# A change to a kernel

A Trainium2 kernel in raw Bass. Each change is traced through the code before it is run; then its result is given, and at the end why.

## The inputs

From the reference program:

~~~python
D_MODEL = 1024
BATCH = 1
SEQ = 256
DEPTH = 2
CTX_LEN = 256
GRID_W = 64
EPS = 1e-6
MLA_HEADS = 4
MLA_Q_RANK = 256
MLA_KV_RANK = 128
MLA_NOPE = 64
MLA_ROPE = 32
MLA_V = 64
ROPE_BASE = 10000.0
Q_BLOCK = 128
NA_HEADS = 4
NA_DIM = 64
NA_KR = 8
NA_KC = 16
ML_HEADS = 4
ML_QK = 64
ML_V = 128
ML_CHUNK = 128
N_EXPERTS = 16
D_EXPERT = 1024
EC_FACTOR = 2
MLA_W = MLA_HEADS * MLA_V
NA_W = NA_HEADS * NA_DIM
ML_W = ML_HEADS * ML_V
IN_SIZES = (MLA_Q_RANK, MLA_KV_RANK, MLA_ROPE,
            NA_W, NA_W, NA_W,
            ML_HEADS * ML_QK, ML_HEADS * ML_QK, ML_W, ML_W, 4 * ML_HEADS,
            3 * D_MODEL)
D_IN = sum(IN_SIZES)
kernel_name = 'hybrid_mla_natten_mlstm_ecmoe_diffusion'
_drawn_inputs = setup_inputs
def setup_inputs(seed: int = 0) -> dict:
    key = jax.random.key(seed)
    ks = iter(jax.random.split(key, 32))
    nrm = lambda shape, scale: jax.random.normal(next(ks), shape, jnp.float32) * scale
    L, D = DEPTH, D_MODEL
    f_bias = jnp.linspace(3.0, 6.0, ML_HEADS)
    gate_base = jnp.concatenate([jnp.zeros(ML_HEADS), f_bias, jnp.zeros(ML_HEADS), f_bias])
    return {
        'x': nrm((BATCH, SEQ, D), 1.0),
        'c': nrm((BATCH, D), 1.0),
        'ctx': nrm((BATCH, CTX_LEN, D), 1.0),
        'c_ctx': nrm((D,), 1.0),
        'w_mod': nrm((L, D, 6 * D), 0.5 * D ** -0.5),
        'b_mod': nrm((L, 6 * D), 0.02),
        'g_pre1': 1.0 + nrm((L, D), 0.02),
        'g_post1': 1.0 + nrm((L, D), 0.02),
        'g_pre2': 1.0 + nrm((L, D), 0.02),
        'g_post2': 1.0 + nrm((L, D), 0.02),
        'w_in': nrm((L, D, D_IN), D ** -0.5),
        'g_q': 1.0 + nrm((L, MLA_Q_RANK), 0.02),
        'g_kv': 1.0 + nrm((L, MLA_KV_RANK), 0.02),
        'w_uq': nrm((L, MLA_Q_RANK, MLA_HEADS, MLA_NOPE + MLA_ROPE), MLA_Q_RANK ** -0.5),
        'w_ukv': nrm((L, MLA_KV_RANK, MLA_HEADS, MLA_NOPE + MLA_V), MLA_KV_RANK ** -0.5),
        'rpb': nrm((L, NA_HEADS, 2 * NA_KR - 1, 2 * NA_KC - 1), 0.1),
        'b_ml_gates': gate_base + nrm((L, 4 * ML_HEADS), 0.1),
        'g_ml': 1.0 + nrm((L, ML_W), 0.02),
        'w_br_mla': nrm((L, MLA_W, D), MLA_W ** -0.5),
        'w_br_na': nrm((L, NA_W, D), NA_W ** -0.5),
        'w_br_ml': nrm((L, ML_W, D), ML_W ** -0.5),
        'w_out': nrm((L, D, D), D ** -0.5),
        'w_router': nrm((L, D, N_EXPERTS), D ** -0.5),
        'w_e1': nrm((L, N_EXPERTS, D, D_EXPERT), D ** -0.5),
        'w_e3': nrm((L, N_EXPERTS, D, D_EXPERT), D ** -0.5),
        'w_e2': nrm((L, N_EXPERTS, D_EXPERT, D), D_EXPERT ** -0.5),
    }
def setup_inputs(seed=0):
    import zlib
    import numpy as np
    out = dict(_drawn_inputs(seed))
    spreads = {}
    factors = {'g_post2': 3.091, 'g_q': 7.716, 'g_kv': 2.715, 'rpb': 5.281}
    for name, (base, spread) in spreads.items():
        noise = np.random.default_rng([zlib.crc32(name.encode()), seed]).standard_normal(out[name].shape)
        drawn = base * np.exp(spread * noise) if base else spread * noise
        out[name] = jnp.asarray(drawn.astype(out[name].dtype))
    for name, factor in factors.items():
        out[name] = (out[name] * factor).astype(out[name].dtype)
    return out
~~~

## The kernel

This version passes the check below. Parts that the changes do not touch are left out, as marked.

~~~python
from contextlib import ExitStack
import numpy as np
import concourse.bass as bass
from concourse import mybir
F32 = mybir.dt.float32
ALU = mybir.AluOpType
ACT = mybir.ActivationFunctionType
AX = mybir.AxisListType
P = 128
D = 1024
KD = D // P
CTX = 256
SEQ = 256
T = CTX + SEQ
EPS = 1e-6
NEG = -1e30
GRID_W = 64
HEADS = 4
Q_RANK = 256
NOPE = 64
ROPE = 32
QK = NOPE + ROPE
NA_KR, NA_KC = 8, 16
RPB_R, RPB_C = 2 * NA_KR - 1, 2 * NA_KC - 1
ML_V = 128
N_EXP = 16
CAP = 32
GROUP = P // CAP
SLOTS = 8
SLOT = 2048
BLK = SLOT // KD
# ... lines 32 to 44 left out
class Layer:
    def __init__(self, n):
        self.n = n
        self.streams = [0, 1] if n == 0 else [1]
        self.chunks = [2 * s + c for s in self.streams for c in range(2)]
        self.t0 = self.chunks[0] * P
        self.tq = slice(self.t0, T)
        self.nt = len(self.chunks)
        self.ns = len(self.streams)
# ... lines 54 to 56 left out
        self.M = CAP * self.ns
        self.NT = P // self.M
        self.NW = D // self.NT
# ... lines 60 to 74 stand in the diff
def before(name, l):
    return LAYER0[name] * l
def mod_steps(step):
# ... lines 78 to 120 left out
def pj_index(l, name):
    return l * len(PROJECTIONS) + PROJECTIONS.index(name)
GROUPS = N_EXP // GROUP
# ... lines 124 to 136 left out
def backbone(nc, x, c, ctx, c_ctx, w_mod, b_mod, g_pre1, g_post1, g_pre2, g_post2, w_in, g_q, g_kv, w_uq, w_ukv,
             rpb, b_ml_gates, g_ml, w_br_mla, w_br_na, w_br_ml, w_out, w_router, w_e1, w_e3, w_e2, rope, out):
    with ExitStack() as stack:
# ... lines 140 to 142 left out
        def sem(name):
            if name not in sems:
                sems[name] = stack.enter_context(nc.semaphore(name))
            return sems[name]
        layers = [Layer(0), Layer(1)]
        X = sb("X", 4, D)
# ... lines 149 to 154 left out
        ones = sb("ones", P)
# ... lines 156 to 159 left out
        iota = sb("iota", CAP)
        wuq = sb("wuq", 2, HEADS, QK + ROPE)
        wukv = sb("wukv", 2, HEADS * 64)
        wrt = sb("wrt", KD, 2 * N_EXP)
        sum4 = sb("sum4", N_EXP)
# ... lines 165 to 169 left out
        modT = sb("modT", 2, 3, 4, 4, 2)
# ... lines 171 to 173 left out
        stat = sb("stat", 64)
# ... lines 175 to 177 left out
        def view(at, *dims):
            n = int(np.prod(dims))
            assert at + n <= ARENA, (at, dims)
            v = arena[:, at:at + n]
            if len(dims) == 1:
                return v
            names = "abcde"[:len(dims)]
            return v.rearrange(f"p ({' '.join(names)}) -> p {' '.join(names)}",
                               **{k: d for k, d in zip(names, dims)})
# ... lines 187 to 221 left out
        merged = view(8192, KD, T)
        sg_m = [view(12288 + 512 * b, T) for b in range(3)]
        tmp_m = view(20480, T)
# ... lines 225 to 235 stand in the diff
        sgh = view(18432, 512)
        hid = view(18944, 512)
        hidT = view(19456, 512)
        G2 = view(19968, 2, D)
        tmp2 = view(9216, D)
        junk2 = view(8192, D)
        aff = view(22016, 4, N_EXP)
        lg = view(22080, 4, N_EXP)
        affT = view(22144, SEQ)
        lgT = view(22400, T)
        wk = [view(22400 + 256 * b, SEQ) for b in range(2)]
        GT = view(22400, 2, SEQ)
# ... lines 248 to 253 stand in the diff
            return modT[:, l, vec // 2, k % 4, 2 * (vec % 2) + k // 4, s:s + 1]
        SH1, SC1, GT1, SH2, SC2, GT2 = range(6)
        def w_slot(n):
# ... lines 257 to 262 left out
        def _(sp):
# ... lines 264 to 269 left out
            for s, src in ((1, x), (0, ctx)):
                sp.dma_start(X[:, 2 * s:2 * s + 2, :], src.rearrange("a (c p) d -> p (a c) d", p=P)).then_inc(sem("x_loaded"), 16)
# ... lines 272 to 275 left out
            for l in range(2):
                n = BASE[l]
                for kind, lw, *a in weight_loads(l):
                    if kind == "branch":
# ... lines 280 to 284 left out
                        cols = slice(jp * BLK, (jp + 1) * BLK)
# ... lines 286 to 304 left out
                sp.wait_ge(sem("x_post2"), before("x_post2", 1) + s + 1)
# ... lines 306 to 308 left out
        def _(pool):
            done = [0]
            def own(ins):
                done[0] += 1
                ins.then_inc(sem("pool_own"), 1)
                pool.wait_ge(sem("pool_own"), done[0])
            def params(l):
                if l:
                    pool.wait_ge(sem("attn_score"), 1)
                pool.dma_start(mgw[:, :, :], w_in[l, :, C_MG:C_BG].rearrange("(k p) n -> p k n", p=P))\
                    .then_inc(sem("params_mg"), 16)
            def params_mla(l):
                for k in range(2):
                    pool.dma_start(wuq[:, k, :, 0:QK], w_uq[l, k * P:(k + 1) * P, :, :]).then_inc(sem("params"), 16)
                for part in range(2):
                    pool.dma_start(wukv[:, part, :].rearrange("p (h e) -> p h e", h=HEADS),
                                   w_ukv[l, :, :, 64 * part:64 * part + 64]).then_inc(sem("params"), 16)
# ... lines 326 to 329 left out
                    pool.wait_ge(sem("mod_row"), o)
# ... lines 331 to 383 left out
            def router_load(l):
                for q in range(4):
                    pool.dma_start(wrt[:, 2 * q:2 * q + 2, 0:N_EXP],
                                   w_router[l, 2 * q * P:2 * (q + 1) * P, :].rearrange("(p k) n -> p k n", k=2))\
                        .then_inc(sem("router_loaded"), 16)
            def gates_weights(l):
                if l:
                    pool.wait_ge(sem("x_post2"), 4)
# ... lines 392 to 399 left out
                pool.wait_ge(sem("params"), before("params", l) + 64)
# ... lines 401 to 406 left out
                pool.wait_ge(sem("n1_tr"), before("n1_tr", l) + KD)
                pool.memset(mv1[:, :, :, ML_V:ML_V + 1], 1.0).then_inc(sem("v_ones"), 1)
                pool.wait_ge(sem("v_ones"), before("v_ones", l) + 1)
            def rel_bias(l):
                pool.wait_ge(sem("mlstm_out"), before("mlstm_out", l) + HEADS)
                for r in range(2):
                    for h in range(HEADS):
                        at = ((l * HEADS + h) * RPB_R + NA_KR - 1 - 2 - r) * RPB_C + NA_KC - GRID_W
# ... lines 415 to 425 left out
                pool.nop().then_inc(sem("rel_ready"), 1)
            mod_rows_wait()
            for l in range(2):
                for f in range(2):
                    for d in range(2):
                        p0 = 64 * f + 32 * d
                        at = (2 * d + f) * HEADS
# ... lines 433 to 436 left out
            params_mla(0)
            mod_rows(1)
            rope_weights(0)
            router_load(0)
# ... lines 441 to 463 stand in the diff
                    v_ones(1)
                    rel_bias(1)
        @block.tensor
        def _(pe):
# ... lines 468 to 473 left out
            def transpose(o, i, n):
                return pe.transpose(o, i, ident[0:n, 0:n])
            def mod_product(o, k):
                w = next_slot()
                for j in range(4):
                    mm = pe.matmul(ps[32 * j:32 * j + 32, 6, :], cT[:, k, :], w[:, 512 * j:512 * j + 512],
                                   start=k == 0, stop=k == KD - 1, skip_group_check=True)
                mm.then_inc(used, 1)
# ... lines 482 to 485 left out
                        pe.wait_ge(sem("mod_row"), o)
# ... lines 487 to 490 left out
            def mod_turn(o):
                l, g = MOD_GROUPS[o]
                src = mod_tmp[:, :] if g == 0 else gate_rows[:, 2 * l + g - 1, :]
                pe.wait_ge(sem("mod_row"), o + 1)
                if o:
                    pe.wait_ge(sem("mod_col"), o)
                for b in range(4):
                    cols = slice(128 * b, 128 * b + 128) if g == 0 else paired(b)
                    mm = transpose(ps[:, 7, 128 * b:128 * b + 128], src[:, cols], P)
                mm.then_inc(sem("mod_tr"), 1)
            def norm_turn(l, which, src, chunks):
# ... lines 502 to 515 left out
                pe.wait_ge(sem("n1_xn"), 4)
# ... lines 517 to 522 left out
                    mm.then_inc(sem("n1_tr"), 1)
# ... lines 524 to 536 left out
                mm.then_inc(sem("proj_ready"), 1)
# ... lines 538 to 546 left out
            for l, L in enumerate(layers):
# ... lines 548 to 573 left out
                    pe.wait_ge(sem("n1_lat"), before("n1_lat", l) + k + 1)
                    pe.wait_ge(sem("n1_ctx"), before("n1_ctx", l) + k + 1)
                    mm = pe.matmul(ps[:, PROJECTION_BANK[i], :], wg_[:, k, :], hT[:, k, :], start=k == 0, stop=k == KD - 1)
                mm.then_inc(sem("proj_ready"), 1)
# ... lines 578 to 667 left out
                mm.then_inc(sem("proj_ready"), 1)
# ... lines 669 to 734 left out
                            mm.then_inc(sem("proj_ready"), 1)
# ... lines 736 to 779 left out
                def spread_gate(which):
# ... lines 781 to 785 left out
                                pe.wait_ge(sem("g1_taken"), before("g1_taken", l) + g - 1)
# ... lines 787 to 792 left out
                for t in L.chunks:
                    for nb in range(D // BLK):
                        if o >= 6:
                            pe.wait_ge(sem("wo_taken"), before("wo_taken", l) + o - 5)
# ... lines 797 to 803 left out
                    if t == L.chunks[0]:
                        if l == 0:
                            mod_turn(3)
                        pe.wait_ge(sem("mod_col"), 6 if l else 4)
# ... lines 808 to 834 stand in the diff
                    mm = transpose(ps[0:R, 2, c2 * P:(c2 + 1) * P],
# ... lines 836 to 864 stand in the diff
                        pe.wait_ge(sem("xs_ctx"), before("xs_ctx", l) + last)
# ... lines 866 to 872 stand in the diff
                    pe.wait_ge(sem("gt_ready"), before("gt_ready", l) + g + 1)
                    pe.wait_ge(sem("ya_added"), before("ya_added", l) + 1 + NB_ * g)
                    for o in range(NB_):
                        si, c2, half = o // 4, (o // 2) % 2, o % 2
# ... lines 877 to 880 left out
                def expert_in(e, m):
                    for q in range(4):
                        if e % GROUP == 0 and m == 0:
                            x_at = 2 * (e // GROUP) + q // 2 + 1
                            pe.wait_ge(sem("xs_lat"), before("xs_lat", l) + x_at)
                            if L.ns == 2:
                                pe.wait_ge(sem("xs_ctx"), before("xs_ctx", l) + x_at)
                        w = next_slot().rearrange("p (k n) -> p k n", k=2)
                        if q == 0 and e:
                            if m == 0:
                                pe.wait_ge(sem("silu"), before("silu", l) + e)
# ... lines 892 to 904 left out
                def expert_out(e):
# ... lines 906 to 908 left out
                    for q in range(4):
                        w = next_slot().rearrange("p (k n) -> p k n", k=2)
                        for k in range(2):
                            kk = 2 * q + k
                            lhs = hidT[:, (kk % nb) * P + (kk // nb) * M:(kk % nb) * P + (kk // nb) * M + M]
                            for j in range(NT):
                                mm = pe.matmul(ps[M * j:M * j + M, 3, 0:NW], lhs,
# ... lines 916 to 922 stand in the diff
                        expert_in(e, 0)
# ... lines 924 to 935 stand in the diff
                        expert_out(e - 1)
                scatter(GROUPS - 1)
                if l == 0:
                    pe.wait_ge(sem("ya_added"), 8 * GROUPS + 1)
        @block.scalar
        def _(act):
            done = [0]
            def own(ins):
                done[0] += 1
                ins.then_inc(sem("act_own"), 1)
                act.wait_ge(sem("act_own"), done[0])
            def copy(o, i):
                return act.activation(o, i, ACT.Copy)
            def rstd(o, i, n):
                own(act.activation(o, i, ACT.Ln, bias=eps_t[:, 0:1], scale=1.0 / n))
                return act.activation(o, o, ACT.Exp, scale=-0.5)
            def exp_ln():
                act.preload_act_table_set("natural_log_exp_and_others")
            def mod_cols(o):
                l, g = MOD_GROUPS[o]
                act.wait_ge(sem("mod_tr"), o + 1)
                src = ps[:, 7, :].rearrange("p (b j r) -> p b j r", b=4, r=32)[:, :, :, 0:2]
                copy(modT[:, l, g, :, :, :], src).then_inc(sem("mod_col"), 1)
            def norm_stat(which, t, junk):
                own(act.activation(junk, X[:, t, :], ACT.Square, accum_out=stat[:, t:t + 1]))
                rstd(stat[:, t:t + 1], stat[:, t:t + 1], D).then_inc(sem(f"n{which}_rstd"), 1)
            def norm_ctx(l, which, dst):
                n = f"n{which}"
                sc, sh = ((SC1, SH1), (SC2, SH2))[which - 1]
                for k in range(KD):
                    act.wait_ge(sem(f"{n}_tr"), before(f"{n}_tr", l) + k + 1)
                    act.activation(dst[:, k, 0:CTX], ps[:, k % 2, 0:CTX], ACT.Identity, bias=mod_col(l, sh, k, 0),
                                   scale=mod_col(l, sc, k, 0)).then_inc(sem(f"{n}_ctx"), 1)
# ... lines 969 to 973 left out
                act.wait_ge(sem("proj_ready"), i + 1)
# ... lines 975 to 988 left out
            for l, L in enumerate(layers):
# ... lines 990 to 994 left out
                        act.wait_ge(sem("x_post2"), t + 1)
# ... lines 996 to 998 left out
                        act.wait_ge(sem("n1_tr"), k + 1)
                        copy(hT[:, k, 0:CTX], ps[:, k % 2, 0:CTX]).then_inc(sem("raw_ctx"), 1)
                    mod_cols(0)
                    act.wait_ge(sem("mod_col"), 1)
# ... lines 1003 to 1006 left out
                            .then_inc(sem("n1_ctx"), 1)
# ... lines 1008 to 1104 left out
                for i in range(nu + 1):
                    if i < nu:
# ... lines 1107 to 1110 left out
                        act.activation(Pa[i % 2][:, 0:n_], ps[:, i % 2, 0:n_], ACT.Exp, bias=stat[:, 32 + i % 2:33 + i % 2],
                                       accum_out=stat[:, 34 + i % 2:35 + i % 2]).then_inc(sem("attn_exp"), 1)
# ... lines 1113 to 1119 left out
                for u in range(24):
# ... lines 1121 to 1125 left out
                    act.activation(sg_m[u % 3][:, tq], src[:, tq], ACT.Sigmoid).then_inc(sem("mg_sig"), 1)
# ... lines 1127 to 1130 left out
                def gate_rows_taken(which, G):
                    for si, s in enumerate(L.streams):
                        for half in range(2):
                            act.wait_ge(sem(f"g{which}_ready"), before(f"g{which}_ready", l) + 2 * si + half + 1)
                            copy(G[:, s, 512 * half:512 * half + 512], ps[:, gate_bank(which, 2 * si + half), :]).then_inc(sem(f"g{which}_taken"), 1)
                def post_stat(which, t, Y, junk):
                    own(act.activation(junk, Y[:, t, :], ACT.Square, accum_out=stat[:, 40 + t:41 + t]))
                    rstd(stat[:, 40 + t:41 + t], stat[:, 40 + t:41 + t], D).then_inc(sem(f"post{which}_rstd"), 1)
# ... lines 1139 to 1144 stand in the diff
                    if j == 0:
                        if l == 0:
                            mod_cols(3)
# ... lines 1148 to 1169 stand in the diff
                        if i == 0:
                            act.wait_ge(sem("gathered"), before("gathered", l) + 4 * g + 2 * b + 1)
                        ins = act.activation(XST[g % 2][:, k, :, 0:CAP],
                                             ps[:, 4 + b, i * P:(i + 1) * P].rearrange("p (e j) -> p e j", e=GROUP),
# ... lines 1174 to 1179 stand in the diff
                    if e < N_EXP:
                        act.wait_ge(used, expert_load(l, e, 0, 3) + 1)
                        if e:
                            act.wait_ge(sem("hid_ready"), before("hid_ready", l) + e)
                        act.activation(sgh[:, 0:NW], ps[:, 0, 0:NW], ACT.Silu).then_inc(sem("silu"), 1)
                    if e:
# ... lines 1186 to 1197 stand in the diff
                    post_stat(2, t, Ya, junk2)
        @block.vector
        def _(dve):
            done = [0]
            def own(ins):
                done[0] += 1
                ins.then_inc(sem("dve_own"), 1)
                dve.wait_ge(sem("dve_own"), done[0])
            def mod_row(o):
                l, g = MOD_GROUPS[o]
                dst = mod_tmp[:, :] if g == 0 else gate_rows[:, 2 * l + g - 1, :]
                dve.wait_ge(used, mod_loaded(o))
                dve.wait_ge(sem("mod_rows_ready"), o + 1)
                own(dve.tensor_tensor(dst, ps[:, 6, :], b_row[:, :], ALU.add))
                dve.scalar_tensor_tensor(out=dst, in0=dst, scalar=one_add[:, g:g + 1], in1=g_row[:, :],
                                         op0=ALU.add, op1=ALU.mult).then_inc(sem("mod_row"), 1)
            def norm_rows(l, which, j, t, dst):
                n = f"n{which}"
                dve.wait_ge(sem(f"{n}_rstd"), before(f"{n}_rstd", l) + j + 1)
                a, b = dst[:, t, :], X[:, t, :]
                if which == 2:
                    a, b = a.rearrange("p (q k i) -> p q k i", q=4, k=2), b.rearrange("p (q i k) -> p q k i", q=4, k=2)
                dve.tensor_scalar(a, b, stat[:, t:t + 1], None, ALU.mult).then_inc(sem(f"{n}_xn"), 1)
            def norm_lat(l, which, hdst):
                n = f"n{which}"
                sc, sh = ((SC1, SH1), (SC2, SH2))[which - 1]
                for k in range(KD):
                    dve.wait_ge(sem(f"{n}_tr"), before(f"{n}_tr", l) + k + 1)
                    dve.tensor_scalar(hdst[:, k, CTX:T], ps[:, 2 + k % 2, 0:SEQ], mod_col(l, sc, k, 1), mod_col(l, sh, k, 1),
                                      ALU.mult, ALU.add).then_inc(sem(f"{n}_lat"), 1)
            dve.wait_ge(sem("consts_ready"), 1)
            for l, L in enumerate(layers):
                tq, nt = L.tq, L.nt
# ... lines 1231 to 1234 left out
                        dve.wait_ge(sem("n1_tr"), k + 1)
                        dve.tensor_copy(hT[:, k, CTX:T], ps[:, 2 + k % 2, 0:SEQ]).then_inc(sem("raw_lat"), 1)
                    mod_row(0)
                    dve.wait_ge(sem("mod_col"), 1)
# ... lines 1239 to 1242 left out
                            .then_inc(sem("n1_lat"), 1)
# ... lines 1244 to 1412 left out
                def post(which, j, t, Y, G, tmp):
                    s = t // 2
                    if t % 2 == 0:
                        dve.wait_ge(sem(f"g{which}_taken"), before(f"g{which}_taken", l) + 2 * L.streams.index(s) + 2)
                    dve.wait_ge(sem(f"post{which}_rstd"), before(f"post{which}_rstd", l) + j + 1)
                    own(dve.scalar_tensor_tensor(out=tmp, in0=Y[:, t, :], scalar=stat[:, 40 + t:41 + t], in1=G[:, s, :],
# ... lines 1419 to 1441 stand in the diff
                dve.tensor_tensor(af, lgs, per_token(60), ALU.mult).then_inc(sem("aff_ready"), 1)
                dve.wait_ge(sem("affT_tr"), before("affT_tr", l) + 1)
                own(dve.tensor_copy(wk[0][0:R, :], ps[0:R, 2, 0:SEQ]))
                for r in range(CAP // 8):
                    own(dve.max(top8[0:R, :], wk[r % 2][0:R, :]))
                    own(dve.match_replace(wk[(r + 1) % 2][0:R, :], top8[0:R, :], wk[r % 2][0:R, :], -1.0))
                own(dve.tensor_scalar(msk[0:R, :], wk[0][0:R, :], 0.0, None, ALU.is_lt))
                own(dve.tensor_tensor_scan(out=affT[0:R, :], data0=ones[0:R, 0:1].to_broadcast([R, SEQ]), data1=msk[0:R, :],
                                           initial=0.0, op0=ALU.mult, op1=ALU.add))
                own(dve.tensor_tensor(csum[0:R, :], affT[0:R, :], msk[0:R, :], ALU.mult))
# ... lines 1452 to 1463 stand in the diff
                        b, i = divmod(k, 4)
                        if i == 0:
                            dve.wait_ge(sem("gathered"), before("gathered", l) + ns * (2 * g + b + 1))
                        ins = dve.tensor_scalar(XST[g % 2][:, k, :, (ns - 1) * CAP:ns * CAP],
                                                ps[:, 6 + b, i * P:(i + 1) * P].rearrange("p (e j) -> p e j", e=GROUP),
                                                mod_col(l, SC2, k, 1), mod_col(l, SH2, k, 1), ALU.mult, ALU.add)
                        if i == 3:
                            ins.then_inc(sem("xs_lat"), 1)
                def scatter_add(g):
                    for o in range(NB_):
                        si, c2, half = o // 4, (o // 2) % 2, o % 2
                        y = Ya[:, 2 * L.streams[si] + c2, half * 512:(half + 1) * 512]
                        dve.wait_ge(sem("scattered"), before("scattered", l) + g * NB_ + (o + 1))
                        dve.tensor_tensor(y, y, ps[:, 4 + o % 4, :], ALU.add).then_inc(sem("ya_added"), 1)
                dve.wait_ge(sem("ya_added"), before("ya_added", l) + 1)
# ... lines 1479 to 1484 stand in the diff
                        gathered_lat(g + 1)
                    if e < N_EXP:
                        dve.wait_ge(sem("silu"), before("silu", l) + e + 1)
                        dve.wait_ge(used, expert_load(l, e, 1, 3) + 1)
                        dve.tensor_tensor(hid[:, 0:NW], sgh[:, 0:NW], ps[:, 1, 0:NW], ALU.mult)\
                            .then_inc(sem("hid_ready"), 1)
                    if e:
                        ee = (e - 1) % GROUP
                        dve.wait_ge(used, expert_load(l, e - 1, 2, 3) + 1)
                        for j in range(4):
                            si, at = y_piece(L, j)
# ... lines 1496 to 1499 left out
                dve.wait_ge(sem("ya_added"), before("ya_added", l) + NB_ * GROUPS + 1)
# ... lines 1501 to 1503 left out
                    dve.wait_ge(sem("x_post2"), 4)
# ... lines 1505 to 1527 left out
def paired(b):
    return slice(2 * P * (b // 2) + b % 2, 2 * P * (b // 2) + 2 * P, 2)
# ... lines 1530 to 1552 left out
~~~

## The check

Each version is built for the chip and then run in the instruction-level simulator with its race detector on. The run must end, and the outputs must be finite and agree with the reference within bounds. A version can fail by a data race, a semaphore race, a deadlock, NaN or inf, wrong values, a read of memory that it has not written, or a refusal by the build. The simulator fills memory that was never written with NaN and refuses most reads of bytes that still belong to an earlier tile.

## Change 1, to the kernel above

~~~diff
--- before.py
+++ after.py
@@ -60,15 +60,15 @@
 UNITS0, PAIRS0 = 32, 8
 LAYER0 = dict(
     params_mg=16, params=64, wgp_ready=1, wuqr_ready=1, v_ones=1, rel_loaded=16 * 2 * HEADS, rel_mm=1, rel_turned=1, rel_ready=1,
-    n1_rstd=4, n1_xn=4, n1_tr=KD, n1_lat=KD, n1_ctx=KD, n2_rstd=4, n2_xn=4, n2_tr=KD, n2_lat=KD, n2_ctx=KD,
+    n1_rstd=4, n1_xn=4, n1_tr=KD, n1_lat=KD, n1_ctx=KD, n2_rstd=4, router_scaled=1, shift_ready=1, xt_lo=4, xt_hi=4, xt_act=4, xt_dve=4,
     abs_f=1, log1p=1, rows_ready=1, rows_tr=1, cols_ready=1, sc_ready=HEADS, nm_ready=PAIRS0, e1_ready=4 * PAIRS0,
     exp_done=4 * PAIRS0, p_ready=PAIRS0, num_ready=2 * PAIRS0, num_used=2 * PAIRS0, head_rstd=1, hn_ready=1,
     hm_tr=HEADS, mlstm_out=HEADS, krw_ready=1, sq_ready=1, lowrank_ready=1, roped=1,
     attn_score=UNITS0, attn_max=UNITS0, attn_exp=UNITS0, attn_p=UNITS0, attn_tr=UNITS0, attn_pt=UNITS0,
     attn_v=UNITS0 // 2, attn_o=UNITS0 // 2, mg_gate=18, mg_sig=24, mg_branch=24, mg_used=24, merged=KD,
     wo_ready=16, wo_taken=16, g1_ready=4, g1_taken=4, g2_ready=4, g2_taken=4, post1_rstd=4, post2_rstd=4,
-    x_post1=4, x_post2=4, logit_parts=1, lgT_ready=1, logits=1, lg_shift=1, lg_exp=1, aff_ready=1, affT_tr=1, rank_ready=1, rank_tr=1,
-    routed=4, weighted=1, gathered=16, gt_tr=4, gt_ready=4, xs_lat=8, xs_ctx=8, silu=N_EXP,
+    x_post1=4, x_post2=4, logit_parts=4, lgT_ready=4, logits=4, lg_shift=1, lg_exp=1, aff_ready=1, affT_tr=1, rank_ready=1, rank_tr=1,
+    hot_ready=16, rows_scaled=16, weighted=4, gathered=16, gt_tr=4, gt_ready=4, xs_lat=8, xs_ctx=8, silu=N_EXP,
     hid_ready=N_EXP, hid_tr=N_EXP, hidT_ready=N_EXP, y_taken=N_EXP,
     scattered=32, ya_added=33,
 )
@@ -225,11 +225,9 @@
         Ym = view(14336, 4, D)
         G1 = view(18432, 2, D)
         tmp1 = view(20480, D)
-        junk_y = view(21504, D)
-        xn2 = view(0, 4, D)
-        Ssel = view(4096, 2, 2, 512)
-        Sg = view(6144, 2, 2, 512)
-        h2T = view(8192, KD, T)
+        junk_y = view(0, D)
+        hot, Sr, Sg = (view(4096 + 512 * b, 2, 2, P) for b in range(3))
+        XT = view(8192, 4, KD, P)
         XST = [view(8192 + 2048 * b, KD, GROUP, 64) for b in range(2)]
         Yg = view(12288, 2, D)
         Ya = view(14336, 4, D)
@@ -248,6 +246,10 @@
         msk = view(22912, SEQ)
         csum = view(23168, SEQ)
         pmT = view(23424, 2, 32)
+        shl = view(23488, 2, N_EXP)
+        wuq_flat = wuq.rearrange("p k h e -> p (k h e)")
+        wrs = wuq_flat[:, 0:512].rearrange("p (s k e) -> p s k e", s=2, k=KD)
+        wsh = wuq_flat[:, 512:768].rearrange("p (s k e) -> p s k e", s=2, k=KD)
         ps = stack.enter_context(nc.psum_tensor("ps", [P, 8, 512], F32))
         COL_C, COL_GQ, COL_GKV, COL_GML = 0, 16, 20, 22
         def mod_col(l, vec, k, s):
@@ -441,23 +443,40 @@
             rel_bias(0)
             for o in range(2, 5):
                 mod_rows(o)
+            def router_weights(l):
+                pool.wait_ge(sem("router_loaded"), 64 * (l + 1))
+                pool.wait_ge(sem("mod_col"), 6 if l else 3)
+                pool.wait_ge(sem("proj_ready"), pj_index(l, "q3") + 1)
+                for s in layers[l].streams:
+                    for kh in range(2):
+                        ks = slice(4 * kh, 4 * kh + 4)
+                        sc = modT[:, l, SC2 // 2, :, 2 * (SC2 % 2) + kh, s:s + 1]
+                        sh = modT[:, l, SH2 // 2, :, 2 * (SH2 % 2) + kh, s:s + 1]
+                        own(pool.tensor_tensor(wrs[:, s, ks, :], wrt[:, ks, :], sc.to_broadcast([P, 4, 2 * N_EXP]), ALU.mult))
+                        own(pool.tensor_tensor(wsh[:, s, ks, :], wrt[:, ks, 0:N_EXP], sh.to_broadcast([P, 4, N_EXP]), ALU.mult))
+                pool.nop().then_inc(sem("router_scaled"), 1)
             for l, L in enumerate(layers):
+                router_weights(l)
+                if l == 0:
+                    router_load(1)
                 pool.wait_ge(sem("x_post1"), before("x_post1", l) + L.nt)
                 pool.memset(Ya[:, :, :], 0.0).then_inc(sem("ya_added"), 1)
                 if l == 0:
+                    params(1)
+                    pool.wait_ge(sem("logit_parts"), 4)
+                    params_mla(1)
                     mod_rows(5)
-                    params(1)
-                    params_mla(1)
-                pool.wait_ge(sem("routed"), before("routed", l) + 2 * L.ns)
-                if l == 0:
-                    pool.wait_ge(sem("logits"), 1)
-                    router_load(1)
-                for si in range(L.ns):
-                    for c2 in range(2):
-                        g_ = aff[:, c2 * L.ns + si, :].rearrange("p (e j) -> p e j", j=1).to_broadcast([P, N_EXP, CAP])
-                        own(pool.tensor_tensor(Sg[:, si, c2, :].rearrange("p (e j) -> p e j", e=N_EXP),
-                                               Ssel[:, si, c2, :].rearrange("p (e j) -> p e j", e=N_EXP), g_, ALU.mult))
-                pool.nop().then_inc(sem("weighted"), 1)
+                for g in range(GROUPS):
+                    pool.wait_ge(sem("hot_ready"), before("hot_ready", l) + 2 * L.ns * (g + 1))
+                    if g:
+                        pool.wait_ge(sem("gt_tr"), before("gt_tr", l) + g)
+                    for si in range(L.ns):
+                        for c2 in range(2):
+                            g_ = aff[:, c2 * L.ns + si, GROUP * g:GROUP * (g + 1)].rearrange("p (e j) -> p e j", j=1)
+                            own(pool.tensor_tensor(Sg[:, si, c2, :].rearrange("p (e j) -> p e j", e=GROUP),
+                                                   hot[:, si, c2, :].rearrange("p (e j) -> p e j", e=GROUP),
+                                                   g_.to_broadcast([P, GROUP, CAP]), ALU.mult))
+                    pool.nop().then_inc(sem("weighted"), 1)
                 if l == 0:
                     gates_weights(1)
                     rope_weights(1)
@@ -808,27 +827,49 @@
                         spread_gate(1)
                 pe.wait_ge(sem("wo_ready"), before("wo_ready", l) + o)
                 pe.nop().then_inc(used, 1)
+                pe.wait_ge(sem("router_scaled"), l + 1)
+                pe.wait_ge(sem("g1_taken"), before("g1_taken", l) + 2 * L.ns)
+                for si, s in enumerate(L.streams):
+                    mm = pe.matmul(ps[:, 6, si * P:(si + 1) * P], ones[:, :], wsh[:, s, :, :].rearrange("p k e -> p (k e)"),
+                                   start=True, stop=True)
+                mm.then_inc(sem("shift_ready"), 1)
+                pe.wait_ge(sem("wo_taken"), before("wo_taken", l) + o)
+                def turn_rows(j):
+                    t, b = L.chunks[j], 4 * (j % 2)
+                    pe.wait_ge(sem("x_post1"), before("x_post1", l) + j + 1)
+                    if j >= 2:
+                        pe.wait_ge(sem("xt_act"), before("xt_act", l) + j - 1)
+                        pe.wait_ge(sem("xt_dve"), before("xt_dve", l) + j - 1)
+                    for k in range(KD):
+                        mm = transpose(ps[:, b + k // 4, k % 4 * P:(k % 4 + 1) * P], X[:, t, paired(k)], P)
+                        if k == 3:
+                            mm.then_inc(sem("xt_lo"), 1)
+                    mm.then_inc(sem("xt_hi"), 1)
+                def logit_parts(j):
+                    t = L.chunks[j]
+                    pe.wait_ge(sem("xt_act"), before("xt_act", l) + j + 1)
+                    pe.wait_ge(sem("xt_dve"), before("xt_dve", l) + j + 1)
+                    for r in range(2):
+                        for b in range(4):
+                            mm = pe.matmul(ps[32 * b:32 * b + 32, 2, t * P:(t + 1) * P], wrs[:, t // 2, 4 * r + b, :],
+                                           XT[:, t, 4 * r + b, :], start=r == 0, stop=r == 1, skip_group_check=True)
+                    mm.then_inc(sem("logit_parts"), 1)
+                def logit_sums(j):
+                    t = L.chunks[j]
+                    at = (t % 2 * L.ns + L.streams.index(t // 2)) * N_EXP
+                    pe.wait_ge(sem("lgT_ready"), before("lgT_ready", l) + j + 1)
+                    pe.matmul(ps[:, 3, at:at + N_EXP], lgT[:, t * P:(t + 1) * P], sum4[:, :], start=True, stop=True)\
+                        .then_inc(sem("logits"), 1)
+                for j in range(L.nt):
+                    turn_rows(j)
+                    if L.nt == 4 and j == 0:
+                        continue
+                    for i in ([0, 1] if L.nt == 4 and j == 1 else [j]):
+                        logit_parts(i)
+                        logit_sums(i)
                 if l == 0:
-                    pe.wait_ge(sem("g1_taken"), 4)
-                    for k in range(KD):
+                    for k in range(3):
                         mod_product(4, k)
-                pe.wait_ge(sem("wo_taken"), before("wo_taken", l) + o)
-                norm_turn(l, 2, xn2, L.chunks)
-                pe.wait_ge(sem("router_loaded"), 64 * (l + 1))
-                for r in range(2):
-                    for j in range(4):
-                        mm = pe.matmul(ps[32 * j:32 * j + 32, 0, tq], wrt[:, 4 * r + j, :], h2T[:, 4 * r + j, tq],
-                                       start=r == 0, stop=r == 1)
-                mm.then_inc(sem("logit_parts"), 1)
-                pe.wait_ge(sem("lgT_ready"), before("lgT_ready", l) + 1)
-                for c2 in range(2):
-                    for si, s in enumerate(L.streams):
-                        t = 2 * s + c2
-                        at = (c2 * L.ns + si) * N_EXP
-                        mm = pe.matmul(ps[:, 1, at:at + N_EXP], lgT[:, t * P:(t + 1) * P], sum4[:, :], start=True, stop=True)
-                mm.then_inc(sem("logits"), 1)
-                if l == 0:
-                    mod_turn(4)
                 R = N_EXP * L.ns
                 pe.wait_ge(sem("aff_ready"), before("aff_ready", l) + 1)
                 for c2 in range(2):
@@ -836,29 +877,32 @@
                                    aff[:, c2 * L.ns:(c2 + 1) * L.ns, :].rearrange("p s e -> p (s e)"), P)
                 mm.then_inc(sem("affT_tr"), 1)
                 if l == 0:
-                    pe.wait_ge(sem("mod_col"), 5)
-                spread_gate(2)
+                    for k in range(3, KD):
+                        mod_product(4, k)
                 pe.wait_ge(sem("rank_ready"), before("rank_ready", l) + 1)
                 for c2 in range(2):
                     mm = transpose(ps[:, 3, 32 * c2:32 * c2 + R], csum[0:R, c2 * P:(c2 + 1) * P], R)
                 mm.then_inc(sem("rank_tr"), 1)
-                pe.wait_ge(sem("g2_taken"), before("g2_taken", l) + 2 * L.ns)
                 M, NT, NW = L.M, L.NT, L.NW
                 nb, NB_ = NW // P, 4 * L.ns
                 def gather(g):
+                    pe.wait_ge(sem("rows_scaled"), before("rows_scaled", l) + 2 * L.ns * (g + 1))
+                    if g == 1:
+                        pe.wait_ge(sem("g2_taken"), before("g2_taken", l) + 2 * L.ns)
                     if g >= 2:
                         pe.wait_ge(sem("ya_added"), before("ya_added", l) + 1 + NB_ * (g - 1))
                     for b in range(2):
                         for si, s in enumerate(L.streams):
+                            if l == 0 and g == 0 and s:
+                                pe.wait_ge(sem("mod_row"), 5)
                             for i in range(4):
                                 k = 4 * b + i
                                 for c2 in range(2):
-                                    mm = pe.matmul(ps[:, 4 + 2 * s + b, i * P:(i + 1) * P], xn2[:, 2 * s + c2, k * P:(k + 1) * P],
-                                                   Ssel[:, si, c2, g * P:(g + 1) * P], start=c2 == 0, stop=c2 == 1)
+                                    mm = pe.matmul(ps[:, 4 + 2 * s + b, i * P:(i + 1) * P], X[:, 2 * s + c2, paired(k)],
+                                                   Sr[:, si, c2, :], start=c2 == 0, stop=c2 == 1)
                             mm.then_inc(sem("gathered"), 1)
                 def turn_gates(g):
-                    if g == 0:
-                        pe.wait_ge(sem("weighted"), before("weighted", l) + 1)
+                    pe.wait_ge(sem("weighted"), before("weighted", l) + g + 1)
                     last = 2 * min(g + 2, GROUPS)
                     pe.wait_ge(sem("xs_lat"), before("xs_lat", l) + last)
                     if L.ns == 2:
@@ -866,7 +910,7 @@
                     for si in range(L.ns):
                         for c2 in range(2):
                             mm = transpose(ps[:, 4, (2 * si + c2) * P:(2 * si + c2 + 1) * P],
-                                           Sg[:, si, c2, g * P:(g + 1) * P], P)
+                                           Sg[:, si, c2, :], P)
                     mm.then_inc(sem("gt_tr"), 1)
                 def scatter(g):
                     pe.wait_ge(sem("y_taken"), before("y_taken", l) + (g + 1) * GROUP)
@@ -916,7 +960,6 @@
                                                w[:, k, j * NW:(j + 1) * NW], start=kk == 0, stop=kk == KD - 1)
                         mm.then_inc(used, 1)
                 pe.wait_ge(sem("ya_added"), before("ya_added", l) + 1)
-                pe.wait_ge(sem("routed"), before("routed", l) + 2 * L.ns)
                 gather(0)
                 for e in range(N_EXP + 1):
                     if e < N_EXP:
@@ -924,12 +967,21 @@
                     if e:
                         turn_units(e - 1)
                     g, at = divmod(e, GROUP)
+                    if e == 1:
+                        pe.wait_ge(sem("xs_lat"), before("xs_lat", l) + 2)
+                        if L.ns == 2:
+                            pe.wait_ge(sem("xs_ctx"), before("xs_ctx", l) + 2)
+                        spread_gate(2)
                     if at == 1 and g:
+                        if l == 0 and g == 1:
+                            pe.wait_ge(sem("mod_col"), 5)
                         scatter(g - 1)
                     if at == 2 and g + 1 < GROUPS:
                         gather(g + 1)
                     if at == 3:
                         turn_gates(g)
+                        if l == 0 and g == 0:
+                            mod_turn(4)
                     if e < N_EXP:
                         expert_in(e, 1)
                     if e:
@@ -1139,6 +1191,9 @@
                 o = 0
                 for j, t in enumerate(L.chunks):
                     for nb in range(4):
+                        if j and nb == 3:
+                            act.wait_ge(sem("x_post1"), before("x_post1", l) + j)
+                            norm_stat(2, L.chunks[j - 1], junk_y)
                         act.wait_ge(sem("wo_ready"), before("wo_ready", l) + o + 1)
                         copy(Ym[:, t, nb * BLK:(nb + 1) * BLK], ps[:, o % 6, 0:BLK]).then_inc(sem("wo_taken"), 1)
                         o += 1
@@ -1148,22 +1203,44 @@
                         gate_rows_taken(1, G1)
                     act.wait_ge(sem("wo_taken"), before("wo_taken", l) + o)
                     post_stat(1, t, Ym, junk_y)
-                    if j:
-                        act.wait_ge(sem("x_post1"), before("x_post1", l) + j)
-                        norm_stat(2, L.chunks[j - 1], junk_y)
+                def rows_turned(j):
+                    act.wait_ge(sem("xt_lo"), before("xt_lo", l) + j + 1)
+                    copy(XT[:, L.chunks[j], 0:4, :], ps[:, 4 * (j % 2), :].rearrange("p (k t) -> p k t", k=4))\
+                        .then_inc(sem("xt_act"), 1)
+                def parts_taken(j):
+                    cols = slice(L.chunks[j] * P, (L.chunks[j] + 1) * P)
+                    act.wait_ge(sem("logit_parts"), before("logit_parts", l) + j + 1)
+                    copy(lgT[:, cols], ps[:, 2, cols]).then_inc(sem("lgT_ready"), 1)
+                if nt == 4:
+                    rows_turned(0)
+                    rows_turned(1)
+                    parts_taken(0)
+                    parts_taken(1)
+                    rows_turned(2)
+                    parts_taken(2)
+                else:
+                    rows_turned(0)
+                    parts_taken(0)
+                tl = L.chunks[-1]
                 act.wait_ge(sem("x_post1"), before("x_post1", l) + nt)
-                norm_stat(2, L.chunks[-1], junk_y)
-                if l == 0:
-                    norm_ctx(l, 2, h2T)
-                act.wait_ge(sem("logit_parts"), before("logit_parts", l) + 1)
-                copy(lgT[:, tq], ps[:, 0, tq]).then_inc(sem("lgT_ready"), 1)
+                own(act.activation(junk_y, X[:, tl, :], ACT.Square, accum_out=stat[:, tl:tl + 1]))
+                rows_turned(nt - 1)
+                rstd(stat[:, tl:tl + 1], stat[:, tl:tl + 1], D).then_inc(sem("n2_rstd"), 1)
+                parts_taken(nt - 1)
                 act.wait_ge(sem("lg_shift"), before("lg_shift", l) + 1)
                 act.activation(lg[:, 0:2 * L.ns, :], lg[:, 0:2 * L.ns, :], ACT.Exp).then_inc(sem("lg_exp"), 1)
-                if l == 0:
-                    mod_cols(4)
-                gate_rows_taken(2, G2)
                 act.preload_act_table(ACT.Silu)
                 NW = L.NW
+                def scale_rows(g):
+                    for si, s in enumerate(L.streams):
+                        for c2 in range(2):
+                            n = 2 * L.ns * g + 2 * si + c2
+                            act.wait_ge(sem("hot_ready"), before("hot_ready", l) + n + 1)
+                            if g and si == 0 and c2 == 0:
+                                act.wait_ge(sem("gathered"), before("gathered", l) + 2 * L.ns * g)
+                            t = 2 * s + c2
+                            act.activation(Sr[:, si, c2, :], hot[:, si, c2, :], ACT.Identity, scale=stat[:, t:t + 1])\
+                                .then_inc(sem("rows_scaled"), 1)
                 def gathered_ctx(g):
                     for k in range(KD):
                         b, i = divmod(k, 4)
@@ -1174,6 +1251,7 @@
                                              ACT.Identity, bias=mod_col(l, SH2, k, 0), scale=mod_col(l, SC2, k, 0))
                         if i == 3:
                             ins.then_inc(sem("xs_ctx"), 1)
+                scale_rows(0)
                 if L.ns == 2:
                     gathered_ctx(0)
                 for e in range(N_EXP + 1):
@@ -1186,12 +1264,18 @@
                         act.wait_ge(sem("hid_tr"), before("hid_tr", l) + e)
                         copy(hidT[:, 0:NW], ps[:, 2, 0:NW]).then_inc(sem("hidT_ready"), 1)
                     g, at = divmod(e, GROUP)
+                    if e == 1:
+                        gate_rows_taken(2, G2)
+                    if at == 1 and g + 1 < GROUPS:
+                        scale_rows(g + 1)
                     if at == 2 and g + 1 < GROUPS and L.ns == 2:
                         gathered_ctx(g + 1)
                     if at == 3:
                         act.wait_ge(sem("gt_tr"), before("gt_tr", l) + g + 1)
                         copy(GT[:, 0:L.ns, :], ps[:, 4, 0:256 * L.ns].rearrange("p (s t) -> p s t", s=L.ns))\
                             .then_inc(sem("gt_ready"), 1)
+                        if l == 0 and g == 0:
+                            mod_cols(4)
                 exp_ln()
                 for j, t in enumerate(L.chunks):
                     act.wait_ge(sem("ya_added"), before("ya_added", l) + 4 * L.ns * (GROUPS - 1) + 2 * (j + 1) + 1)
@@ -1419,23 +1503,39 @@
                                                  op0=ALU.mult, op1=ALU.mult))
                     dve.tensor_tensor(X[:, t, :], X[:, t, :], tmp, ALU.add).then_inc(sem(f"x_post{which}"), 1)
                     dve.wait_ge(sem(f"x_post{which}"), before(f"x_post{which}", l) + j + 1)
-                for j, t in enumerate(L.chunks):
-                    post(1, j, t, Ym, G1, tmp1)
-                    if j:
-                        norm_rows(l, 2, j - 1, L.chunks[j - 1], xn2)
-                norm_rows(l, 2, nt - 1, L.chunks[-1], xn2)
-                norm_lat(l, 2, h2T)
-                if l == 0:
-                    mod_row(4)
                 ns = L.ns
                 R = N_EXP * ns
-                lgp = ps[:, 1, 0:2 * R].rearrange("p (a e) -> p a e", e=N_EXP)
                 lgs, af = lg[:, 0:2 * ns, :], aff[:, 0:2 * ns, :]
+                def rows_turned(j):
+                    dve.wait_ge(sem("xt_hi"), before("xt_hi", l) + j + 1)
+                    dve.tensor_copy(XT[:, L.chunks[j], 4:KD, :], ps[:, 4 * (j % 2) + 1, :].rearrange("p (k t) -> p k t", k=4))\
+                        .then_inc(sem("xt_dve"), 1)
+                def logits_of(j):
+                    t = L.chunks[j]
+                    si = L.streams.index(t // 2)
+                    a = t % 2 * ns + si
+                    dve.wait_ge(sem("logits"), before("logits", l) + j + 1)
+                    dve.wait_ge(sem("n2_rstd"), before("n2_rstd", l) + j + 1)
+                    own(dve.scalar_tensor_tensor(out=lg[:, a, :], in0=ps[:, 3, a * N_EXP:(a + 1) * N_EXP], scalar=stat[:, t:t + 1],
+                                                 in1=shl[:, si, :], op0=ALU.mult, op1=ALU.add))
+                for j, t in enumerate(L.chunks[:-1]):
+                    post(1, j, t, Ym, G1, tmp1)
+                for j in range(nt // 2):
+                    rows_turned(j)
+                post(1, nt - 1, L.chunks[-1], Ym, G1, tmp1)
+                dve.wait_ge(sem("shift_ready"), l + 1)
+                own(dve.tensor_reduce(shl[:, 0:ns, :], ps[:, 6, 0:P * ns].rearrange("p (s k e) -> p s e k", s=ns, k=KD),
+                                      AX.X, ALU.add))
+                for j in range(nt // 2, nt - 1):
+                    rows_turned(j)
+                for j in range(nt - 1):
+                    logits_of(j)
+                rows_turned(nt - 1)
+                logits_of(nt - 1)
                 def per_token(at):
                     return stat[:, at:at + 2 * ns].rearrange("p (a e) -> p a e", e=1).to_broadcast([P, 2 * ns, N_EXP])
-                dve.wait_ge(sem("logits"), before("logits", l) + 1)
-                own(dve.tensor_reduce(stat[:, 52:52 + 2 * ns], lgp, AX.X, ALU.max, negate=True))
-                dve.tensor_tensor(lgs, lgp, per_token(52), ALU.add).then_inc(sem("lg_shift"), 1)
+                own(dve.tensor_reduce(stat[:, 52:52 + 2 * ns], lgs, AX.X, ALU.max, negate=True))
+                dve.tensor_tensor(lgs, lgs, per_token(52), ALU.add).then_inc(sem("lg_shift"), 1)
                 dve.wait_ge(sem("lg_exp"), before("lg_exp", l) + 1)
                 own(dve.tensor_reduce(stat[:, 56:56 + 2 * ns], lgs, AX.X, ALU.add))
                 own(dve.reciprocal(stat[:, 60:60 + 2 * ns], stat[:, 56:56 + 2 * ns]))
@@ -1452,12 +1552,20 @@
                 dve.tensor_scalar(csum[0:R, :], csum[0:R, :], -1.0, None, ALU.add).then_inc(sem("rank_ready"), 1)
                 dve.wait_ge(sem("rank_tr"), before("rank_tr", l) + 1)
                 own(dve.tensor_copy(pmT[:, :, 0:R], ps[:, 3, 0:64].rearrange("p (c r) -> p c r", c=2)[:, :, 0:R]))
-                io = iota[:, :].rearrange("p (a j) -> p a j", a=1).to_broadcast([P, N_EXP, CAP])
-                for si in range(ns):
-                    for c2 in range(2):
-                        s_ = Ssel[:, si, c2, :].rearrange("p (e j) -> p e j", e=N_EXP)
-                        pm = pmT[:, c2, si * N_EXP:(si + 1) * N_EXP].rearrange("p (e j) -> p e j", j=1)
-                        dve.tensor_tensor(s_, io, pm.to_broadcast([P, N_EXP, CAP]), ALU.is_equal).then_inc(sem("routed"), 1)
+                io = iota[:, :].rearrange("p (a j) -> p a j", a=1).to_broadcast([P, GROUP, CAP])
+                def one_hot(g):
+                    if g:
+                        dve.wait_ge(sem("weighted"), before("weighted", l) + g)
+                        dve.wait_ge(sem("rows_scaled"), before("rows_scaled", l) + 2 * ns * g)
+                    for si in range(ns):
+                        for c2 in range(2):
+                            at = si * N_EXP + GROUP * g
+                            pm = pmT[:, c2, at:at + GROUP].rearrange("p (e j) -> p e j", j=1).to_broadcast([P, GROUP, CAP])
+                            dve.tensor_tensor(hot[:, si, c2, :].rearrange("p (e j) -> p e j", e=GROUP), io, pm, ALU.is_equal)\
+                                .then_inc(sem("hot_ready"), 1)
+                one_hot(0)
+                if l == 0:
+                    mod_row(4)
                 NW, NB_ = L.NW, 4 * ns
                 def gathered_lat(g):
                     for k in range(KD):
@@ -1479,6 +1587,8 @@
                 gathered_lat(0)
                 for e in range(N_EXP + 1):
                     g, at = divmod(e, GROUP)
+                    if at == 0 and g + 1 < GROUPS:
+                        one_hot(g + 1)
                     if at == 1 and g:
                         scatter_add(g - 1)
                     if at == 2 and g + 1 < GROUPS:
~~~

### Trace

1. Hunks in order.
- LAYER0: drops `n2_xn`, `n2_tr`, `n2_lat`, `n2_ctx`, `routed`. Adds `router_scaled`, `shift_ready`, `xt_*`, `hot_ready=16`, `rows_scaled=16`. `logits`, `lgT_ready`, `logit_parts`, `weighted` become 4.
- Views: `junk_y` at 0, `hot/Sr/Sg` at 4096..5632, `XT` 8192..12288, `shl` 23488..23520, `wrs/wsh` inside `wuq`.
- Pool: `router_weights`, earlier `router_load(1)`, per-group `Sg`.
- PE: shift matmul (bank 6), `turn_rows` (0,1,4,5), `logit_parts` (2), `logit_sums` (3), split `mod_product(4)`, later `spread_gate(2)` and `mod_turn(4)`.
- ACT: earlier `norm_stat`, `rows_turned`, `parts_taken`, `scale_rows`.
- DVE: `logits_of`, `shl` reduce, `one_hot`, moved `mod_row(4)`.

2. Are the views legal? `wuq` holds 2·4·128 = 1024 floats. `wrs` takes 512 = 2·8·32 and `wsh` 256 = 2·8·16. `shl` ends at 23520; ARENA's definition and whether the `wuq` object offers `rearrange` are left out. `pmT` ends at 23488, where `shl` starts, and `shl` takes 32 floats.

3. Is `wuq` free for `wrs`? Pool waits `proj_ready` for `q3`; the order of PROJECTIONS is left out. In layer 0 `params_mla(1)` overwrites it only after `logit_parts` reaches 4, and the shift matmuls precede those on PE, whose matmuls complete in order. `router_load(1)` overwrites `wrt` after Pool's own reads, each closed by `own`.

4. Is SC2 ready? SC2 = 4 gives group 2, SH2 = 3 group 1 index 2+kh. The wait is `mod_col` 3. MOD_GROUPS is left out, but the old code ran layer 0's norm before `mod_row(4)` and placed groups 1 and 2 as `gate_rows[2*l+g-1]`. The slice is [P,4,1] broadcast to [P,4,32], which fits.

5. Does the algebra hold? Logit = rstd·Σx·(sc·w) + Σsh·w. `paired(k)` takes columns 256(k//2)+k%2+2p, the same as the `(p k)` load of `wrt`. The ones matmul places Σ_p of `wsh` at si·128 on all partitions, and "p (s k e) -> p s e k" sums k. Gather multiplies raw X by hot·rstd. The values agree.

6. Does `junk_y` at 0 hit live data? ACT's first write follows `wo_ready`, which follows every PE read of the first region in queue order; non-PE readers are left out. `junk_y` no longer covers `lg` (22080), which DVE now writes early.

7. `XT` overlays `merged`. Writes follow `xt_lo`/`xt_hi`, issued after all the `wo` matmuls. `XST[0]` is written after the gather, which follows the last `logit_parts` on PE. Closed.

8. `turn_rows`: j=0 banks 0,1; j=1 banks 4,5; j=2 waits `xt_act`,`xt_dve` ≥ 1; j=3 waits ≥ 2. ACT reads bank b after `xt_lo` while PE fills b+1, so no bank is shared. All six `wo` banks are drained by `wo_taken`.

9. Bank 2: does `logit_parts(j)` meet ACT's copy of j−1? `logit_sums(j-1)` waits `lgT_ready`, incremented by that copy, before `logit_parts(j)`. Each b has its own quadrant, so the start flags do not disturb one another. Closed.

10. Bank 6: shift waits `g1_taken`. DVE reduces it under `own`, then does `rows_turned(2)`. PE needs `xt_dve` ≥ 4 in `logit_parts(3)` before `mod_product(4,0)`. The gather of s=1 waits `mod_row` 5. Closed in layer 0; in layer 1 `xt_dve` 2 follows the reduce.

11. Bank 3 in layer 0, nt=4. PE order: turn 0, turn 1, parts 0, sums 0, parts 1, sums 1, turn 2, parts 2, sums 2, turn 3, parts 3, sums 3. DVE order: rows 0, rows 1, post 3, reduce, rows 2, `logits_of` 0, 1, 2, rows 3, `logits_of` 3. Each `logits_of(j)` reads `ps[:, 3, ...]` after waiting `logits` ≥ j+1.
- sums(1) against `logits_of(0)`: DVE passed `xt_hi` ≥ 3, issued by PE after sums(1). Ordered.
- sums(3) against `logits_of(0..2)`: PE needs `xt_dve` 4, which follows them. Ordered.
- sums(2) against `logits_of(0)` and `(1)`: PE needs `xt_dve` 3, incremented by rows 2 before `logits_of(0)`, then `logit_parts` 3, ACT's copy and `lgT_ready` 3. No link comes from `logits_of(0)` or `(1)`. DVE needs only `logits` 1 and 2. Nothing orders them.
The columns differ (a=0 at 0..15, a=2 at 32..47 and so on), but all four quadrants of bank 3 are shared. The Trainium skill's PSUM page says PE writing and VectorE reading one bank and quadrant collide even at disjoint columns, and that bank × quadrant must be guarded. In likely timing the two reads finish before PE's eight matmuls and ACT's copy end, so only a detector working from ordering would report it.

12. Layer 1, nt=2: DVE reads sums(0) in `logits_of(0)` before rows 1, and PE's sums(1) needs `xt_dve` 2. Ordered.

13. Deadlock: ACT at nb=3 waits `x_post1` ≥ j. DVE's post j−1 needs `post1_rstd` j and `g1_taken`, both issued by ACT in the previous chunk. `n2_rstd` 3 comes at j=3, 4 after `rows_turned(3)`; the own waits of PE's turn 3 are `x_post1` 4 and `xt_*` 2. Pool's `mod_rows(5)` waits `mod_row` 5, which DVE does after `one_hot(0)` without needing Pool's `weighted`.

14. Groups: `one_hot(1)` at e=0 waits `weighted` 1 and `rows_scaled` 2ns. `one_hot(2)` at e=4 waits `weighted` 2, which needs `gt_tr` 1 from PE e=3, which needs `xs_lat` 4 from DVE e=2. `one_hot(3)` at e=8 needs `gt_tr` 2 from e=7. `turn_gates(3)` at e=15 needs `weighted` 4, after `gt_tr` 3 at e=11. No cycle. `Sr` reuse waits `gathered` 2ns·g, `hot` reuse waits both readers.

15. `scale_rows` reads ACT-written `stat`. Its `hot_ready` wait leads back through DVE's `n2_rstd` waits. `mod_turn(4)` on bank 7 follows `xs_lat` 4 in `turn_gates(0)`, and `scatter(0)` waits `mod_col` 5. Gate banks for `spread_gate(2)` are left out; gather(1) waits `g2_taken`.

16. Weighing: semaphore totals, algebra and reuse waits close. The one open place is bank 3, where `logit_sums(2)` in layer 0 may be written while DVE reads chunks 0 and 1. Forecast: a bank conflict reported as a data race, though ordinary timing keeps the accesses apart and a pass is quite possible.

Verdict before the run: it fails with a data race (chance of passing: 50 in 100).

### Result

The version failed with a data race.

~~~text
PsumBankConflict: PSUM bank conflict (core 0): PE WRITE(ps) and the earlier DVE READ(ps) both use PSUM bank 3, partitions 0-31, and nothing orders them: the earlier instruction is DVE instruction #373 and engine PE is only synchronized with DVE instructions through #371.
Prior Instruction I-9853 : DVE TensorScalarPtr wait:S[n2_rstd]>=2 out=[dt.float32@arena_set+22112:[[23568, 128], [1, 16]]] in=[dt.float32@ps_set+1568:[[4096, 128], [1, 16]], dt.float32@stat_set+1:[[64, 128], [1, 1]], dt.float32@arena_set+23488:[[23568, 128], [1, 16]]] op0=AluOpType.mult reverse0=False op1=AluOpType.add reverse1=False apply_transpose=False is_tensor_scalar_addr=False is_scalar_tensor_tensor=True is_tensor_tensor_scan=False negate_second_output=False  update:S[dve_own]++1
Current Instruction I-3012 :  PE Matmult wait:S[lgT_ready]>=3 out=[dt.float32@ps_set+1552:[[4096, 128], [1, 16]]] in=[dt.float32@sum4_set:[[16, 128], [1, 16]], dt.float32@arena_set+22656:[[23568, 128], [1, 128]]] start_tensor_calc=True stop_tensor_calc=True tile_size=(128, 128) tile_position=(0, 0)  update:S[logits]++1
~~~

## Trying a fix

Step 11 found it. DVE #373 is `logits_of(1)`: `ps_set+1568` is bank 3's start 1536 plus 32, and `n2_rstd` is at least 2. PE's write at 1552 is `logit_sums(2)`. DVE must read chunks 0 and 1 before `rows_turned(2)`, yet after `logit_sums(1)`.

~~~diff
--- before.py
+++ after.py
@@ -1527,7 +1527,9 @@
                 own(dve.tensor_reduce(shl[:, 0:ns, :], ps[:, 6, 0:P * ns].rearrange("p (s k e) -> p s e k", s=ns, k=KD),
                                       AX.X, ALU.add))
+                dve.wait_ge(sem("logits"), before("logits", l) + nt // 2)
+                for j in range(nt // 2):
+                    logits_of(j)
                 for j in range(nt // 2, nt - 1):
                     rows_turned(j)
-                for j in range(nt - 1):
                     logits_of(j)
                 rows_turned(nt - 1)
~~~

Both early reads finish under `own` before `xt_dve` reaches 3, which PE needs for `logit_sums(2)`. The wait for two logits replaces the order that `xt_hi` gave between `logit_sums(1)` and `logits_of(0)`. `logits_of(2)` precedes the fourth `xt_dve`. Neither early read waits on `rows_turned(2)`, so no cycle appears; layer 1 keeps its order. The remaining risk is a second fault in the expert phase, whose gate banks are left out; a pass is likelier than not. Chance of passing: 73 in 100.

The patched version passed the check.

The pass confirms the cause: no bank conflict is reported any more, and the second fault the forecast feared did not show; the patched version was not run on a chip. The patch cures the fault by giving both early reads a place between `logit_sums(1)` and `rows_turned(2)`. It gives up an overlap: `logit_parts(2)` now also waits for those reads, through `xt_dve` 3. The new wait and the reorder were not tested apart.

## Why change 1 failed

The rule is on the Trainium skill's PSUM page and in the message: two engines must be ordered per bank and quadrant, even at different columns.

The kernel before the change issued all its logit matmuls before one `logits` increment, so no read fell between them.

On a chip an overlap raises `PSUM_COLLISION` and the reader mostly gets wrong data. Nothing in the code prevents that overlap, though whether typical timing produces it is not run.

The trace in hindsight. The forecast was right, and step 11 decided it. One clause of that step is too narrow: "DVE needs only `logits` 1 and 2" leaves out the `n2_rstd` waits, and the message shows `wait:S[n2_rstd]>=2` on the read. Those increments come from ACT before `logit_sums(2)` and do not order the pair, so the conclusion stands. Its view that "likely timing" ends the reads first was a guess; the check goes by order, so that was no ground for an even chance. Step 13 is wrong on one detail: it puts `g1_taken` in the previous chunk, but ACT raises all of it at `j == 0` in `gate_rows_taken(1, G1)`. That is no later than the step assumed, so its finding on deadlock stands. The result settles step 2's doubts: the arena row is 23568 floats, above 23520, and the `wuq` view builds. Steps 3, 4, 6 and 15 rested partly on left-out lines (PROJECTIONS, MOD_GROUPS, non-PE readers of the first region, gate banks). The patched version keeps those parts and passed, which supports them in the simulator only.

To carry over. When one batch of PSUM results is split into per-chunk matmuls and reads, trace for each later matmul which earlier read in the same bank and quadrant its waits really cover; disjoint columns do not count, and a wait met by an instruction issued before that read does not cover it.
